# A change to a kernel

A Trainium2 kernel in raw Bass. Each change is traced through the code before it is run; then its result is given, and at the end why.

## The inputs

From the reference program:

~~~python
D_MODEL = 1024
BATCH = 1
SEQ = 1024
DEPTH = 1
HEAD_DIM = 64
FOX_HEADS = 8
FOX_WIDTH = FOX_HEADS * HEAD_DIM
MLSTM_HEADS = 8
MLSTM_QK_DIM = 32
MLSTM_V_DIM = 64
MLSTM_QK_WIDTH = MLSTM_HEADS * MLSTM_QK_DIM
MLSTM_V_WIDTH = MLSTM_HEADS * MLSTM_V_DIM
MIX_WIDTH = FOX_WIDTH + MLSTM_V_WIDTH
CONV_WIDTH = 4
FOX_BLOCK = 128
MLSTM_CHUNK = 64
SPLIT_WIDTHS = (FOX_WIDTH, FOX_WIDTH, FOX_WIDTH, FOX_HEADS,
                MLSTM_QK_WIDTH, MLSTM_QK_WIDTH, MLSTM_V_WIDTH,
                MLSTM_HEADS, MLSTM_HEADS, MLSTM_V_WIDTH)
IN_PROJ_WIDTH = sum(SPLIT_WIDTHS)
N_EXPERTS = 32
TOP_K = 4
D_EXPERT = D_MODEL
SWIGLU_ALPHA = 1.702
SWIGLU_LIMIT = 7.0
MOE_BLOCK = 128
NORM_EPS = 1e-5
kernel_name = "hymba_fox_mlstm_moe_layer"
_drawn_inputs = setup_inputs
def setup_inputs(seed: int = 0) -> dict:
    key = jax.random.key(seed)
    ks = jax.random.split(key, 20)
    n = jax.random.normal
    L = DEPTH
    return {
        "x": n(ks[0], (BATCH, SEQ, D_MODEL), jnp.float32),
        "attn_norm_w": 1.0 + 0.02 * n(ks[1], (L, D_MODEL), jnp.float32),
        "w_in": n(ks[2], (L, D_MODEL, IN_PROJ_WIDTH), jnp.float32) * D_MODEL ** -0.5,
        "fox_f_bias": 3.0 + 0.5 * n(ks[3], (L, FOX_HEADS), jnp.float32),
        "fox_q_norm_w": 1.0 + 0.02 * n(ks[4], (L, HEAD_DIM), jnp.float32),
        "fox_k_norm_w": 1.0 + 0.02 * n(ks[5], (L, HEAD_DIM), jnp.float32),
        "fox_out_norm_w": 1.0 + 0.02 * n(ks[6], (L, FOX_WIDTH), jnp.float32),
        "mlstm_conv_w": 0.5 * n(ks[7], (L, CONV_WIDTH, 2 * MLSTM_QK_WIDTH), jnp.float32),
        "mlstm_i_bias": 0.1 * n(ks[8], (L, MLSTM_HEADS), jnp.float32),
        "mlstm_f_bias": 3.0 + 0.5 * n(ks[9], (L, MLSTM_HEADS), jnp.float32),
        "mlstm_out_norm_w": 1.0 + 0.02 * n(ks[10], (L, MLSTM_V_WIDTH), jnp.float32),
        "w_out": n(ks[11], (L, MIX_WIDTH, D_MODEL), jnp.float32) * MIX_WIDTH ** -0.5,
        "moe_norm_w": 1.0 + 0.02 * n(ks[12], (L, D_MODEL), jnp.float32),
        "router_w": n(ks[13], (L, D_MODEL, N_EXPERTS), jnp.float32) * D_MODEL ** -0.5,
        "router_b": 0.01 * n(ks[14], (L, N_EXPERTS), jnp.float32),
        "expert_w_gate_up": n(ks[15], (L, N_EXPERTS, D_MODEL, 2 * D_EXPERT), jnp.float32) * D_MODEL ** -0.5,
        "expert_b_gate_up": 0.01 * n(ks[16], (L, N_EXPERTS, 2 * D_EXPERT), jnp.float32),
        "expert_w_down": n(ks[17], (L, N_EXPERTS, D_EXPERT, D_MODEL), jnp.float32) * D_EXPERT ** -0.5,
        "expert_b_down": 0.01 * n(ks[18], (L, N_EXPERTS, D_MODEL), jnp.float32),
    }
def setup_inputs(seed=0):
    import zlib
    import numpy as np
    out = dict(_drawn_inputs(seed))
    spreads = {}
    factors = {'mlstm_i_bias': 8.0, 'expert_b_gate_up': 8.0, 'expert_b_down': 8.0}
    for name, (base, spread) in spreads.items():
        noise = np.random.default_rng([zlib.crc32(name.encode()), seed]).standard_normal(out[name].shape)
        drawn = base * np.exp(spread * noise) if base else spread * noise
        out[name] = __import__('jax').numpy.asarray(drawn.astype(out[name].dtype))
    for name, factor in factors.items():
        out[name] = (out[name] * factor).astype(out[name].dtype)
    return out
~~~

## The kernel

This version passes the check below. Parts that the changes do not touch are left out, as marked.

~~~python
import math
import concourse.bass as bass
from concourse import mybir
P = 128
D = 1024
S = 1024
TT = S // P
KT = D // P
H = 8
HD = 64
QK = 32
AUG = HD + 2
SC = 2 * HD
VA = HD + 1
NE = 32
TOPK = 4
CH = 512
W_IN = 3096
EPS = 1e-5
ALPHA = 1.702
LIMIT = 7.0
NEG = -1e30
UN = 64
NW = 3 * UN
# ... lines 25 to 27 left out
NCH = 6
GU = 4
HC = CH // 2
C_FQ, C_FK, C_FV, C_FF, C_MQ, C_MV, C_MI, C_MF, C_MO = 0, 512, 1024, 1536, 1544, 2056, 2568, 2576, 2584
def layer_kernel(nc, A, out):
# ... lines 33 to 40 left out
    A_E = A_RAW + 48 * KB
# ... lines 42 to 44 left out
        def take(self, name, shape, dt=f32):
            n = 4
            for d in shape[1:]:
                n *= d
            t = nc.alloc_sbuf_tensor_at(name, shape, dt, offset=self.at)
            self.at += (n + 63) // 64 * 64
            assert self.at <= self.end, name
            return t
# ... lines 53 to 59 left out
    left = nc.sbuf_usable_end - A_E
    ext = Region(A_E, left)
    ident = ext.take("ident", [P, P])
    ones = ext.take("ones", [P, P])
    before = ext.take("before", [P, P])
# ... lines 65 to 95 left out
    bank_pairs = [nc.alloc_psum_tensor(f"banks{2 * i}_{2 * i + 1}", [P, 2 * CH], f32) for i in range(4)]
    ps = [bank_pairs[i // 2][:, (i % 2) * CH:(i % 2 + 1) * CH] for i in range(8)]
    def pair(i, n):
        return bank_pairs[i][:, 0:n]
# ... lines 100 to 126 left out
    def mm3(pe, o, lh, ll, rh, rl, start, stop):
        pe.matmul(o, lh, rh, start=start, stop=False)
        pe.matmul(o, lh, rl, start=False, stop=False)
        return pe.matmul(o, ll, rh, start=False, stop=stop)
# ... lines 131 to 153 left out
    def stage1():
        s_x = [sem("s1_x0"), sem("s1_x1")]
# ... lines 156 to 434 left out
    def stage2():
# ... lines 436 to 444 left out
        with nc.Block() as block:
# ... lines 446 to 496 left out
            def _(act):
# ... lines 498 to 500 left out
                def spread(t):
                    if t >= 2:
                        act.wait_ge(s_S, t - 1)
                    for h in range(H):
                        rows = slice(32 * (h % 4), 32 * (h % 4) + 32)
# ... lines 506 to 528 left out
            def _(dve):
# ... lines 530 to 563 left out
                for t in range(TT):
# ... lines 565 to 586 left out
                    for h in range(H):
                        j, g = h % 4, h // 4
                        rows, cols = slice(32 * j, 32 * j + 32), slice(j * VA, (j + 1) * VA)
# ... lines 590 to 692 left out
    def stage3():
# ... lines 694 to 701 left out
        with nc.Block() as block:
# ... lines 703 to 724 left out
            def _(pool):
# ... lines 726 to 742 left out
                def scale(t):
# ... lines 744 to 762 left out
            def _(act):
                act.activation(cneg[0:H], R[0:H], ACT.Copy, scale=-1.0).then_inc(s_cneg, 1)
                def turned(kind, i, g):
# ... lines 766 to 768 left out
                    if kind == "p":
# ... lines 770 to 773 left out
                        act.activation(PTS[:, slot % 4, 0, 0:w], b[:, 0:w * P].rearrange("p (j c) -> p j c", c=P), ACT.Copy).then_inc(s_hi, 1)
                    elif kind == "k":
                        act.activation(KA[:, 4 * g:4 * g + 4, tok(i)], b[:].rearrange("p (h c) -> p h c", h=4), ACT.Copy).then_inc(s_hi, 1)
                    else:
                        act.activation(QA[:, i % 2, 4 * g:4 * g + 4], b[:].rearrange("p (h c) -> p h c", h=4), ACT.Copy).then_inc(s_hi, 1)
                def values_hi(t):
                    act.wait_ge(s_vl[t % 2], 16 * (t // 2 + 1))
                    act.activation(VHL[:, t, :, 0], vraw[:, t % 2].rearrange("p (h d) -> p h d", h=H), ACT.Copy).then_inc(s_vhi, 1)
# ... lines 782 to 807 left out
            def _(dve):
                dve.tensor_copy(QB[HD:HD + 32].rearrange("p a h c -> p (a h c)"), bc(ones[HD:HD + 32, 0:1], [32, 2 * H * P])).then_inc(s_one, 1)
                dve.wait_ge(s_cneg, 1)
                dve.scalar_tensor_tensor(out=cneg2[0:H], in0=R[0:H], scalar=-1.0, in1=cneg[0:H].bitcast(f32), op0=ALU.mult, op1=ALU.subtract).then_inc(s_cneg, 1)
                def turned(kind, i, g):
# ... lines 813 to 815 left out
                    if kind == "p":
                        w = len(blocks_of(i // H, g))
                        at = PTS[:, PT_OF[kind, i, g] % 4]
                        dve.tensor_tensor(at[:, 1, 0:w], b[:, 0:w * P].rearrange("p (j c) -> p j c", c=P), at[:, 0, 0:w].bitcast(f32), ALU.subtract).then_inc(s_lo, 1)
                    elif kind == "k":
                        dve.tensor_tensor(KB_[0:HD, 4 * g:4 * g + 4, tok(i)], b[0:HD].rearrange("p (h c) -> p h c", h=4),
                                          KA[0:HD, 4 * g:4 * g + 4, tok(i)].bitcast(f32), ALU.subtract).then_inc(s_lo, 1)
                    else:
                        at = QA[HD:P, i % 2, 4 * g:4 * g + 4]
                        dve.tensor_tensor(at, b[HD:P].rearrange("p (h c) -> p h c", h=4), at.bitcast(f32), ALU.subtract).then_inc(s_lo, 1)
                def values_lo(t):
                    dve.wait_ge(s_vhi, t + 1)
                    dve.tensor_tensor(VHL[:, t, :, 1], vraw[:, t % 2].rearrange("p (h d) -> p h d", h=H), VHL[:, t, :, 0].bitcast(f32), ALU.subtract).then_inc(s_vlo, 1)
# ... lines 829 to 835 left out
                def outputs(t, g):
                    dve.wait_ge(s_pv, PT_OF["p", t * H + 4 * g + 3, t // 4] + 1)
                    dve.tensor_reduce(MIX[:, t, 4 * g * HD:(4 * g + 4) * HD].rearrange("p (h d) -> p h d", h=4),
                                      ps[6 + g].rearrange("p (h a d) -> p h d a", h=4, a=2), X, ALU.add).then_inc(s_o, 1)
# ... lines 840 to 845 left out
                def squares(t):
# ... lines 847 to 849 left out
                    dve.tensor_reduce(fsum[:, t % 2], osq[:].rearrange("p (h c) -> p h c", h=H), X, ALU.add).then_inc(s_fsum, 1)
# ... lines 851 to 964 left out
    def stage4():
# ... lines 966 to 968 left out
        s_wb, s_rw, s_x, s_st = s4("wb"), s4("rw"), [s4("x0"), s4("x1")], [s4("st0"), s4("st1")]
# ... lines 970 to 972 left out
        with nc.Block() as block:
            @block.sync
            def _(sp):
# ... lines 976 to 981 left out
                for t in range(TT + 1):
                    if t < TT:
                        if t >= 2:
                            sp.wait_ge(s_x1, t - 1)
                        sp.dma_start(xr[:, t % 2], x2[tok(t), :]).then_inc(s_x[t % 2], 16)
                    if t >= 1:
                        sp.wait_ge(s_x1, t)
                        sp.dma_start(dX1[tok(t - 1), :], x1[:, (t - 1) % 2]).then_inc(s_st[(t - 1) % 2], 16)
                        sp.wait_ge(s_h2, t)
                        sp.dma_start(dH2[tok(t - 1), :], h2[:, (t - 1) % 2]).then_inc(s_sh[(t - 1) % 2], 16)
                for i in range(2):
                    sp.wait_ge(s_st[i], 16 * TT // 2)
# ... lines 994 to 1002 left out
            def _(act):
                def mixed_hi(t):
# ... lines 1005 to 1007 left out
                    act.activation(XT[:, t % 2, 0].rearrange("p k c -> p (k c)"), pair(3, D), ACT.Copy).then_inc(s_mhi, 1)
                mixed_hi(0)
                for c in range(2):
                    for q in range(4):
                        act.wait_ge(s_raw[c][q], 16)
                        act.activation(WH[:, c, 2 * q:2 * q + 2], WRAW[:, c, 2 * q:2 * q + 2], ACT.Copy).then_inc(s_hi, 1)
                for t in range(TT + 1):
                    if t + 1 < TT:
                        mixed_hi(t + 1)
                    if t >= 1:
# ... lines 1018 to 1020 left out
                        act.activation(h2T[:].rearrange("p k c -> p (k c)"), pair(2, D), ACT.Copy).then_inc(s_h2T, 1)
# ... lines 1022 to 1027 left out
            def _(dve):
                def mixed_lo(t):
                    dve.wait_ge(s_mhi, t + 1)
                    dve.tensor_tensor(XT[:, t % 2, 1].rearrange("p k c -> p (k c)"), pair(3, D), XT[:, t % 2, 0].bitcast(f32).rearrange("p k c -> p (k c)"), ALU.subtract).then_inc(s_mlo, 1)
                mixed_lo(0)
                for c in range(2):
                    for q in range(4):
                        dve.wait_ge(s_hi, 4 * c + q + 1)
                        ks = slice(2 * q, 2 * q + 2)
                        dve.tensor_tensor(WL[:, c, ks], WRAW[:, c, ks], WH[:, c, ks].bitcast(f32), ALU.subtract).then_inc(s_w, 1)
                dve.wait_ge(s_wb, 16)
                dve.wait_ge(s_rw, 32)
                for t in range(TT):
# ... lines 1041 to 1043 left out
                    dve.wait_ge(s_x[t % 2], 16 * (t // 2 + 1))
                    if t >= 2:
                        dve.wait_ge(s_st[t % 2], 16 * (t // 2))
                        dve.wait_ge(s_ss, t - 1)
                    dve.tensor_tensor(x1[:, t % 2], xr[:, t % 2], pair(t % 2, D), ALU.add).then_inc(s_x1, 1)
# ... lines 1049 to 1054 left out
                    if t >= 1:
                        dve.wait_ge(s_l, t)
                        dve.tensor_tensor(logits[:, t - 1], ps[4][:, 0:NE], rb[:], ALU.add).then_inc(s_lg, 1)
                dve.wait_ge(s_l, TT)
                dve.tensor_tensor(logits[:, TT - 1], ps[4][:, 0:NE], rb[:], ALU.add).then_inc(s_lg, 1)
# ... lines 1060 to 1110 left out
    be = r5.take("be", [P, NE])
# ... lines 1112 to 1128 left out
    def stage5():
# ... lines 1130 to 1134 left out
        with nc.Block() as block:
            @block.sync
            def _(sp):
                sp.wait_ge(s_z, 1)
                sp.dma_start(dTok.rearrange("(s p) a -> s (p a)", p=UN), zrow[0:SBMAX + 2]).then_inc(s_zd, 16)
# ... lines 1140 to 1155 left out
                for i in range(2):
                    sp.dma_start(tokr[0:SBMAX, i * UN:(i + 1) * UN], units[i:i + SBMAX]).then_inc(s_tk, 16)
# ... lines 1158 to 1179 left out
            def _(dve):
# ... lines 1181 to 1184 left out
                dve.tensor_tensor(g4[:], m8[:, :, 0:TOPK], bc(m8[:, :, 0:1], [P, TT, TOPK]), ALU.subtract).then_inc(s_m, 1)
# ... lines 1186 to 1188 left out
                dve.tensor_reduce(selS[:], sel[:].rearrange("p (t k) e -> p t e k", k=TOPK), X, ALU.add).then_inc(s_sel, 1)
# ... lines 1190 to 1197 left out
                for j in range(1, S // UN):
                    link(dve.scalar_tensor_tensor(out=nb[:], in0=cnt, scalar=float(j * UN), in1=nb[:], op0=ALU.is_gt, op1=ALU.add))
                link(dve.tensor_tensor_scan(be[:], onesE[:], nb[:], 0.0, ALU.mult, ALU.add))
                link(dve.tensor_tensor(bs[:], be[:], nb[:], ALU.subtract))
                link(dve.scalar_tensor_tensor(out=rank[:], in0=bc(bs[:].unsqueeze(1), [P, TT, NE]), scalar=float(UN), in1=ps[0][:, 0:TT * NE].rearrange("p (t e) -> p t e", e=NE), op0=ALU.mult, op1=ALU.add))
                link(dve.tensor_tensor(rank[:], rank[:], tsum[:, 0:TT], ALU.add))
# ... lines 1204 to 1206 left out
                link(dve.tensor_reduce(posf[:], prod[:], X, ALU.add))
                dve.tensor_copy(pos[:], posf[:]).then_inc(s_pos, 1)
                link(dve.tensor_scalar(ns[:], nb[:], 0.0, None, ALU.is_gt))
                for j in range(3, S // UN, 3):
                    link(dve.scalar_tensor_tensor(out=ns[:], in0=nb[:], scalar=float(j), in1=ns[:], op0=ALU.is_gt, op1=ALU.add))
                link(dve.tensor_tensor_scan(se[:], onesE[:], ns[:], 0.0, ALU.mult, ALU.add))
                link(dve.tensor_scalar(le[:], se[:], srow[:, 0:1], None, ALU.is_le))
                link(dve.tensor_reduce(entf[:, 0:1], le[:], X, ALU.add))
                link(dve.tensor_scalar(entf[:, 0:1], entf[:, 0:1], float(NE - 1), None, ALU.min))
                link(dve.tensor_scalar(hot[:], iotaE[:], entf[:, 0:1], None, ALU.is_equal))
                link(dve.tensor_tensor(ns[:], ns[:], se[:], ALU.subtract))
                link(dve.scalar_tensor_tensor(out=ns[:], in0=ns[:], scalar=3.0, in1=bs[:], op0=ALU.mult, op1=ALU.add))
                link(dve.scalar_tensor_tensor(out=ns[:], in0=srow[:, 0:1].broadcast_to([P, NE]), scalar=3.0, in1=ns[:], op0=ALU.mult, op1=ALU.add))
                link(dve.tensor_tensor(ns[:], ns[:], hot[:], ALU.mult))
                link(dve.tensor_reduce(entf[:, 1:2], ns[:], X, ALU.add))
                link(dve.tensor_tensor(hot[:], be[:], hot[:], ALU.mult))
                link(dve.tensor_reduce(entf[:, 3:4], hot[:], X, ALU.add))
                link(dve.tensor_tensor(entf[:, 2:3], entf[:, 3:4], entf[:, 1:2], ALU.subtract))
# ... lines 1225 to 1228 left out
                dve.tensor_scalar(diag[:], ident[:, 0:SSB + 1], entf[:, 0:1], None, ALU.mult).then_inc(s_diag, 1)
                link(dve.memset(rowkey[:], -1.0))
                for g in range(4):
                    dve.tensor_scalar(rowkey[32 * g:32 * g + NE, g // 2:g // 2 + 1], srow[32 * g:32 * g + NE], -32.0 * g, None, ALU.add)
                dve.wait_ge(s_braw, 16 * 12)
                up = braw[0:64].rearrange("p (j g n) -> p j g n", j=3, g=2)[:, :, 1]
                dve.tensor_scalar(up, up, 1.0, None, ALU.add).then_inc(s_bt, 1)
                up = braw[64:128, HC:CH]
                dve.tensor_scalar(up, up, 1.0, None, ALU.add).then_inc(s_bt, 1)
                dve.wait_ge(s_bt, 2)
                dve.tensor_copy(btab[:], braw[:]).then_inc(s_bt, 1)
                dve.wait_ge(s_bt, 3)
                for at in (32, 96):
                    rows = slice(at, at + NE)
                    dve.tensor_tensor(btab[rows], braw[rows], btab[rows].bitcast(f32), ALU.subtract)
# ... lines 1244 to 1249 left out
                link(dve.tensor_reduce(gsum[:], g4[:], X, ALU.add))
# ... lines 1251 to 1260 left out
            def _(pe):
# ... lines 1262 to 1268 left out
                for g in range(2):
                    for i in range(2 * GU):
                        c, j = i // 2, i % 2
                        rows, at = slice(64 * (c // 3), 64 * (c // 3) + NE), (c % 3) * CH + g * HC + j * P
                        q, n = c // 3, 6 - 4 * (c // 3)
                        last = pe.transpose(ps[4 + q][:, (g * n + i % 6) * NE:(g * n + i % 6 + 1) * NE], braw[rows, at:at + P], ident[rows, rows])
                last.then_inc(s_bT, 1)
                pe.wait_ge(s_tk, 32)
                pe.transpose(ps[2][:, 0:SBMAX], tokr[0:SBMAX], ident[0:SBMAX, 0:SBMAX]).then_inc(s_tT, 1)
    w_gu = A["expert_w_gate_up"][0].rearrange("e (k p) n -> e p k n", p=P)
    w_dn = A["expert_w_down"][0].rearrange("e (k p) n -> e p k n", p=P)
    b_gu, b_dn = A["expert_b_gate_up"][0], A["expert_b_down"][0]
# ... lines 1281 to 1288 stand in the diff
    r6e = Region(ext.at, nc.sbuf_usable_end - ext.at)
    yb = r6e.take("yb", [P, 2, CH])
    btab = r6e.take("btab", [P, 3 * CH], f32r)
    hot_e = r6e.take("hot_e", [P, 2, P], f32r)
    r6t = Region(A_TR, 4 * KB)
    sg = r6t.take("sg", [P, 2, HC])
    qa = r6t.take("qa", [P, 2, HC])
    xg = r6e.take("xg", [P, 2, D])
# ... lines 1297 to 1301 left out
    HK = KT // 2
    TOP = ALPHA * LIMIT / (1.0 + math.exp(-ALPHA * LIMIT))
    s_raw = [nc.alloc_semaphore(f"s6_raw{i}") for i in range(3)]
    s_hi, s_w = nc.alloc_semaphore("s6_hi"), nc.alloc_semaphore("s6_w")
    def load(sp, c, e):
        for g in range(2):
            if c < GU:
                dst = RAW[:, c % 3, :, g * HC:(g + 1) * HC]
                src = w_gu[bass.ds(e, 1), :, :, g * D + c * HC:g * D + (c + 1) * HC]
            else:
                dst = RAW[:, c % 3, g * HK:(g + 1) * HK]
                src = w_dn[bass.ds(e, 1), :, g * HK:(g + 1) * HK, (c - GU) * CH:(c - GU + 1) * CH]
            sp.dma_start(dst, src.rearrange("a p k n -> p (a k) n")).then_inc(s_raw[c % 3], 16)
    def bias_of(c):
        if c < GU:
            return b_gu.rearrange("e (g n) -> e g n", g=2)[:, :, c * HC:(c + 1) * HC]
        return b_dn[:, (c - GU) * CH:(c - GU + 1) * CH]
    def bias_rows(rows, j, c):
        at = rows[:, j * CH:(j + 1) * CH]
        return at.rearrange("p (g n) -> p g n", g=2) if c < GU else at
    def split_hi(act, i, hf):
        ks = slice(hf * HK, (hf + 1) * HK)
        act.activation(VH[:, i, ks], RAW[:, i, ks], ACT.Copy).then_inc(s_hi, 1)
    def split_lo(dve, i, hf, rounded):
        dve.wait_ge(s_hi, rounded)
        ks = slice(hf * HK, (hf + 1) * HK)
        dve.tensor_tensor(VL[:, i, ks], RAW[:, i, ks], VH[:, i, ks].bitcast(f32), ALU.subtract).then_inc(s_w, 1)
    def stage6():
        def s6(n):
            return sem("s6_" + n)
        s_mm, s_ea, s_up = s6("mm"), s6("evict_act"), s6("up")
        s_waited = s6("waited")
        s_ic, s_xg, s_xT, s_xhi, s_x = s6("ic"), [s6("xg0"), s6("xg1")], s6("xT"), s6("xhi"), s6("x")
        s_a, s_aT, s_ahi, s_act = s6("a"), s6("aT"), s6("ahi"), s6("act")
        s_sg, s_clip = s6("sg"), s6("clip")
# ... lines 1337 to 1343 stand in the diff
            n = eng.value_load(nblk[0:1, 0:1], min_val=1, max_val=SSB)
            with eng.Fori(0, SSB) as s:
                with eng.If(s < n):
                    two = eng.value_load(tab[0:1, bass.ds(s, 1), 2:3], min_val=0, max_val=1)
# ... lines 1348 to 1354 left out
        with nc.Block() as block:
            @block.sync
            def _(sp):
                def wait(s_, value):
                    sp.wait_ge(s_, value)
                    sp.sem_inc(s_waited, 1)
# ... lines 1361 to 1365 left out
                def narrow(s):
                    e, en, fb = begin(s)
                    for c in range(NCH):
                        wait(s_w, s * N2 + (2 * (c + 2) + 2))
                        load(sp, (c + 5) % NCH, e if c == 0 else en)
                        if c >= GU:
                            wait(s_ea, s * N2 + (2 * c + 6))
                            for q in range(2):
                                at = (c - GU) * CH + q * HC
                                sp.dma_start(dY[bass.ds(fb * UN, P), at:at + HC], yb[:, c % 2, q * HC:(q + 1) * HC]).then_inc(s_st[c % 2], 16)
                def wide(s):
                    e, en, fb = begin(s)
                    for c in range(NCH):
                        wait(s_w, s * N2 + (2 * (c + 2) + 2))
# ... lines 1380 to 1386 stand in the diff
                for j in range(2):
                    sp.dma_start(dY[0:P, j * CH:(j + 1) * CH], yb[:, j]).then_inc(s_st[j], 16)
                for c in range(2):
                    sp.wait_ge(s_w, 2 * c + 2)
                    load(sp, c + 3, e0)
                n = superblocks(sp, narrow, wide)
                for i in range(3):
                    wait(s_raw[i], n * 64 + (64 if i < 2 else 32))
                for i in range(2):
                    wait(s_st[i], n * 32 + 16)
            @block.gpsimd
            def _(pool):
                def wait(s_, value):
                    pool.wait_ge(s_, value)
                    pool.sem_inc(s_waited, 1)
                def gather():
                    for h in range(2):
                        m = height(h)
                        pool.indirect_dma_start(xg[0:m, h], None, dH2, bass.IndirectOffsetOnAxis(ap=icur[0:m, 2 * h:2 * h + 1], axis=0)).then_inc(s_xg[h], 16)
                def biases(at, e, count):
                    pool.tensor_copy(bcur[:], btT[:, :, :, bass.ds(e, 1)].rearrange("p g i a -> p g (i a)")).then_inc(s_bcur, 1)
                    pool.tensor_copy(ecur[:], expert[:, at]).then_inc(s_ecur, 1)
                    wait(s_ecur, count)
                    pool.tensor_scalar(hot_e[:], bc(rowkey[:].unsqueeze(2), [P, 2, P]), ecur[:, 0:1], None, ALU.is_equal).then_inc(s_hot, 1)
                def begin(s):
                    fb = pool.value_load(tab[0:1, bass.ds(s + 1, 1), 1:2], min_val=0, max_val=SBMAX - 1)
                    en = pool.value_load(tab[0:1, bass.ds(s + 1, 1), 0:1], min_val=0, max_val=NE - 1)
                    wait(s_xT, s * 2 + 2)
                    wait(s_xg[1], s * 16 + 16)
                    pool.tensor_copy(icur[:], idxall[:, bass.ds(fb, 3)]).then_inc(s_ic, 1)
                    wait(s_ic, s + 2)
                    gather()
                    return en
                def narrow(s):
                    en = begin(s)
                    wait(s_bu, s + 1)
                    biases(bass.ds(s + 1, 1), en, s + 2)
                def wide(s):
                    en = begin(s)
                    for i in range(G2):
                        b = i % 2
                        wait(s_up, s * G2 + (i + 1))
                        wait(s_a, s * G2 + (2 + max(0, i - 1)))
                        pool.tensor_scalar(u1[:, b, 0:NW], zz[:, b, 1], LIMIT + 1.0, 1.0 - LIMIT, ALU.min, ALU.max).then_inc(s_clip, 1)
                    wait(s_bu, s + 1)
# ... lines 1432 to 1436 left out
                biases(slice(0, 1), e0, 1)
                n = superblocks(pool, narrow, wide)
                wait(s_xg[0], n * 16 + 16)
                wait(s_xg[1], n * 16 + 16)
# ... lines 1441 to 1455 stand in the diff
                def round_next(s, c, late=None):
                    act.wait_ge(s_mm, s * N2 + (2 * c + 2))
                    act.wait_ge(s_raw[c % 3], s * 64 + 32 * ((c + 3) // 3 + 1))
                    split_hi(act, c % 3, 0)
# ... lines 1460 to 1462 left out
                def narrow(s):
                    begin(s)
                    act.sem_inc(s_sg, G2)
                    for c in range(NCH):
# ... lines 1467 to 1470 left out
                        act.wait_ge(s_mm, s * N2 + (2 * c + 2))
                        if c < GU:
                            act.wait_ge(s_a, s * G2 + (2 + max(0, c - 1) * 2))
                            act.activation(sg[:, c % 2], ps[2 * (c % 2)][:, 0:HC], ACT.Silu, scale=ALPHA).then_inc(s_ea, 2)
                        else:
                            act.wait_ge(s_st[c % 2], s * 32 + 16)
                            act.activation(yb[:, c % 2], ps[2 * (c % 2)], ACT.Copy).then_inc(s_ea, 2)
                        if c == GU - 1:
                            round_next(s, c, lambda: act_hi(s, GU - 1))
                        else:
                            round_next(s, c)
# ... lines 1482 to 1487 stand in the diff
                        act.activation(lo2[:, b, 0], ps[2 * b][:, NW:2 * NW], ACT.Identity, bias=bcur[:, 0, i:i + 1])
                        act.activation(lo2[:, b, 1], ps[2 * b + 1][:, NW:2 * NW], ACT.Identity, bias=bcur[:, 1, i:i + 1]).then_inc(s_ea, 1)
                        if i >= 1:
                            pair_hi(s, i - 1)
                        act.wait_ge(s_up, s * G2 + (i + 1))
                        act.activation(sg[:, b, 0:NW], zz[:, b, 0], ACT.Silu, scale=ALPHA).then_inc(s_sg, 1)
                        if i == G2 - 1:
                            pair_hi(s, i)
                        if b == 1:
# ... lines 1497 to 1506 stand in the diff
                act.activation(warm[:], onec[:], ACT.Silu).then_inc(s_warm, 1)
                superblocks(act, narrow, wide)
# ... lines 1509 to 1531 stand in the diff
                            tokens_lo(c - GU, s * 2 + (c - GU + 3))
                        if 1 <= c < GU:
                            act_lo(s, c - 1)
                        if c != GU - 1:
                            second_half(s, c)
                        if c < GU:
                            dve.wait_ge(s_ea, s * N2 + (2 * c + 6))
                            dve.wait_ge(s_a, s * G2 + (2 + max(0, c - 1) * 2))
                            dve.tensor_scalar(u1[:, b], ps[2 * b][:, HC:CH], LIMIT + 1.0, 1.0 - LIMIT, ALU.min, ALU.max).then_inc(s_up, 2)
                            dve.wait_ge(s_up, s * G2 + (2 * c + 2))
                            dve.scalar_tensor_tensor(out=qa[:, b], in0=sg[:, b], scalar=TOP, in1=u1[:, b], op0=ALU.min, op1=ALU.mult).then_inc(s_a, 2)
                        if c == GU - 1:
                            second_half(s, c)
                            act_lo(s, c)
                        first_half(s, c)
                def wide(s):
# ... lines 1548 to 1554 stand in the diff
                        dve.wait_ge(s_sg, s * G2 + (i + 1))
                        dve.scalar_tensor_tensor(out=qa[:, b, 0:NW], in0=sg[:, b, 0:NW], scalar=TOP, in1=u1[:, b, 0:NW], op0=ALU.min, op1=ALU.mult).then_inc(s_a, 1)
                        if i == G2 - 1:
                            pair_lo(s, i)
                        if b == 0:
                            second_half(s, i // 2)
                        else:
                            first_half(s, i // 2)
# ... lines 1563 to 1573 stand in the diff
            @block.tensor
            def _(pe):
                def tokens(h, arrived, taken=None):
                    m = height(h)
                    pe.wait_ge(s_xg[h], arrived)
# ... lines 1579 to 1593 stand in the diff
                def turned(s, c):
                    pe.wait_ge(s_a, s * G2 + (2 + (c + 1) * 2))
                    pe.wait_ge(s_act, s * G2 + (2 + max(0, c - 1) * 2))
                    for j in range(2):
                        last = pe.transpose(ps[4 + c % 2][:, j * P:(j + 1) * P], qa[:, c % 2, j * P:(j + 1) * P], ident[:])
                    last.then_inc(s_aT, 2)
                def begin(s):
                    pe.wait_ge(s_x, s * 2 + 2)
# ... lines 1602 to 1637 stand in the diff
                            if j == 0 and k % HK == 0:
                                pe.wait_ge(s_w, s * N2 + (2 * c + 1 + k // HK))
                            for g in range(2):
# ... lines 1641 to 1672 stand in the diff
    yk = r7.take("yk", [P, YR, TOPK, D])
    acc = r7.take("acc", [P, TT, D])
    def stage7():
        def s7(n):
            return sem("s7_" + n)
        s_x, s_k, s_a, s_o = [s7("x0"), s7("x1")], [s7(f"y{i}") for i in range(YR)], s7("acc"), s7("out")
        with nc.Block() as block:
            @block.sync
            def _(sp):
                for t in range(TT):
                    if t >= 2:
                        sp.wait_ge(s_x[t % 2], 16 * (t // 2))
                    sp.dma_start(acc[:, t], dX1[tok(t), :]).then_inc(s_x[t % 2], 16)
# ... lines 1686 to 1697 left out
            def _(dve):
                for t in range(TT):
                    dve.wait_ge(s_x[t % 2], 16 * (t // 2 + 1))
                    dve.wait_ge(s_k[t % YR], 16 * TOPK * (t // YR + 1))
                    for k in range(TOPK):
                        dve.scalar_tensor_tensor(out=acc[:, t], in0=yk[:, t % YR, k], scalar=g4[:, t, k:k + 1], in1=acc[:, t],
                                                 op0=ALU.mult, op1=ALU.add).then_inc(s_a, 1)
# ... lines 1705 to 1725 left out
~~~

## The check

Each version is built for the chip and then run in the instruction-level simulator with its race detector on. The run must end, and the outputs must be finite and agree with the reference within bounds. A version can fail by a data race, a semaphore race, a deadlock, NaN or inf, wrong values, a read of memory that it has not written, or a refusal by the build. The simulator fills memory that was never written with NaN and refuses most reads of bytes that still belong to an earlier tile. The race detector takes semaphore waits and drains, with what follows from them, as order. Queue order serves between TensorE's matmuls and transposes, except in the row-tile case below; on another engine it does not order a compute instruction's write after an earlier compute instruction's read, whatever the distance. It also counts as data races, when nothing orders them, two engines on one PSUM bank and 32-partition quadrant, reads included; two matmuls from different row tiles of one tiling mode into one bank and quadrant; and two Pool instructions in which different Q7 cores both read or both write the same 16 partitions, the cores being counted from each operand's start partition. A wait on an engine's compute instruction covers its earlier compute instructions. Most reads of SBUF or PSUM bytes last written under another tensor's name are refused, padding included.

## Change 1, to the kernel above

~~~diff
--- before.py
+++ after.py
@@ -1281,8 +1281,8 @@
     r6 = Region(A_X, 128 * KB)
     VH = r6.take("VH", [P, 3, KT, CH], f32r)
     VL = r6.take("VL", [P, 3, KT, CH], f32r)
-    T2 = r6.take("T2", [P, 2, KT, NW], f32r)
-    A2 = r6.take("A2", [P, 2, KT, NW], f32r)
+    T2 = r6.take("T2", [P, KT, 2 * NW], f32r)
+    A2 = r6.take("A2", [P, KT, 2 * NW], f32r)
     lo2 = r6.take("lo2", [P, 2, 2, NW])
     zz = r6.take("zz", [P, 2, 2, NW])
     u1 = r6.take("u1", [P, 2, HC])
@@ -1337,7 +1337,12 @@
         s_ecur, s_hot, s_bcur, s_bu = s6("expert_now"), s6("hot"), s6("bias_now"), s6("bias_used")
         s_st, s_y0, s_warm = [s6("st0"), s6("st1")], s6("y0"), s6("warm")
         held.extend([*s_raw, s_hi, s_w])
+        s_yl = s6("left_rows")
         G2, N2 = 2 * GU, 2 * NCH
+        HI, LO = (slice(0, P), slice(P, NW)), (slice(NW + UN, 2 * NW), slice(NW, NW + UN))
+        HI_ALL, LEFT = slice(0, NW), slice(P, 2 * P)
+        yfold = lo2[0:UN].rearrange("p b g n -> p (b g n)")[:, 0:CH]
+        token_bank = (pair(3, KT * P), ps[4])
         def height(h):
             return P if h == 0 else UN
         def superblocks(eng, narrow, wide):
@@ -1380,7 +1385,10 @@
                         load(sp, (c + 5) % NCH, e if c == 0 else en)
                         if c >= GU:
                             for h in range(2):
-                                wait(s_ea, s * N2 + (2 * c + h + 5))
+                                if h == 0:
+                                    wait(s_ea, s * N2 + (2 * c + 5))
+                                else:
+                                    wait(s_yl, s * 2 + (c - GU + 3))
                                 sp.dma_start(dY[bass.ds(fb * UN + h * P, height(h)), (c - GU) * CH:(c - GU + 1) * CH], yb[0:height(h), h]).then_inc(s_st[h], 16)
                 e0 = sp.value_load(tab[0:1, 0, 0:1], min_val=0, max_val=NE - 1)
                 sp.wait_ge(s_y0, 1)
@@ -1441,15 +1449,14 @@
             @block.scalar
             def _(act):
                 def tokens_hi(h, count):
-                    m = height(h)
                     act.wait_ge(s_xT, count)
-                    act.activation(T2[:, 0, :, h * P:h * P + m], pair(3, KT * m).rearrange("p (k c) -> p k c", k=KT), ACT.Copy).then_inc(s_xhi, 1)
+                    act.activation(T2[:, :, HI[h]], token_bank[h].rearrange("p (k c) -> p k c", k=KT), ACT.Copy).then_inc(s_xhi, 1)
                 def act_hi(s, c):
                     act.wait_ge(s_aT, s * G2 + (c + 1) * 2)
-                    act.activation(A2[:, 0, 2 * c:2 * c + 2, 0:P], ps[4 + c % 2][:, 0:HC].rearrange("p (k c) -> p k c", k=2), ACT.Copy, scale=1.0 / ALPHA).then_inc(s_ahi, 2)
+                    act.activation(A2[:, 2 * c:2 * c + 2, HI[0]], ps[4 + c % 2][:, 0:HC].rearrange("p (k c) -> p k c", k=2), ACT.Copy, scale=1.0 / ALPHA).then_inc(s_ahi, 2)
                 def pair_hi(s, i):
                     act.wait_ge(s_a, s * G2 + (2 + i + 1))
-                    act.activation(A2[:, 0, i], qa[:, i % 2, 0:NW], ACT.Copy, scale=1.0 / ALPHA).then_inc(s_ahi, 1)
+                    act.activation(A2[:, i, HI_ALL], qa[:, i % 2, 0:NW], ACT.Copy, scale=1.0 / ALPHA).then_inc(s_ahi, 1)
                 def begin(s):
                     act.wait_ge(s_warm, s + 1)
                     act.activation(warm[:], onec[:], ACT.Silu).then_inc(s_warm, 1)
@@ -1482,6 +1489,7 @@
                 def wide(s):
                     begin(s)
                     act.wait_ge(s_bcur, s + 1)
+                    act.wait_ge(s_yl, s * 2 + 2)
                     for i in range(G2):
                         b = i % 2
                         act.wait_ge(s_mm, s * N2 + (i + 1))
@@ -1497,10 +1505,12 @@
                             round_next(s, i // 2)
                     for c in range(GU, NCH):
                         tokens_hi(c - GU, s * 2 + (c - GU + 3))
-                        for h in range(2):
-                            act.wait_ge(s_mm, s * N2 + (2 * c + h + 1))
-                            act.wait_ge(s_st[h], s * 32 + (32 if c > GU else 16))
-                            act.activation(yb[0:height(h), h], ps[2 * (c % 2) + h][0:height(h)], ACT.Copy).then_inc(s_ea, 1)
+                        act.wait_ge(s_mm, s * N2 + (2 * c + 1))
+                        act.wait_ge(s_st[0], s * 32 + (32 if c > GU else 16))
+                        act.activation(yb[:, 0], ps[2 * (c % 2)], ACT.Copy).then_inc(s_ea, 1)
+                        act.wait_ge(s_mm, s * N2 + (2 * c + 2))
+                        act.wait_ge(s_yl, s * 2 + (c - GU + 2))
+                        act.activation(yfold, ps[2 * (c % 2) + 1][UN:2 * UN], ACT.Copy).then_inc(s_ea, 1)
                         round_next(s, c)
                 tokens_hi(0, 1)
                 tokens_hi(1, 2)
@@ -1509,23 +1519,26 @@
             @block.vector
             def _(dve):
                 def tokens_lo(h, count):
-                    m = height(h)
                     dve.wait_ge(s_xhi, count)
-                    dve.tensor_tensor(T2[:, 1, :, h * P:h * P + m], pair(3, KT * m).rearrange("p (k c) -> p k c", k=KT), T2[:, 0, :, h * P:h * P + m].bitcast(f32), ALU.subtract).then_inc(s_x, 1)
+                    dve.tensor_tensor(T2[:, :, LO[h]], token_bank[h].rearrange("p (k c) -> p k c", k=KT), T2[:, :, HI[h]].bitcast(f32), ALU.subtract).then_inc(s_x, 1)
                 def act_lo(s, c):
                     dve.wait_ge(s_ahi, s * G2 + (c + 1) * 2)
-                    dve.scalar_tensor_tensor(out=A2[:, 1, 2 * c:2 * c + 2, 0:P], in0=ps[4 + c % 2][:, 0:HC].rearrange("p (k c) -> p k c", k=2), scalar=1.0 / ALPHA,
-                                             in1=A2[:, 0, 2 * c:2 * c + 2, 0:P].bitcast(f32), op0=ALU.mult, op1=ALU.subtract).then_inc(s_act, 2)
+                    dve.scalar_tensor_tensor(out=A2[:, 2 * c:2 * c + 2, LO[0]], in0=ps[4 + c % 2][:, 0:HC].rearrange("p (k c) -> p k c", k=2), scalar=1.0 / ALPHA,
+                                             in1=A2[:, 2 * c:2 * c + 2, HI[0]].bitcast(f32), op0=ALU.mult, op1=ALU.subtract).then_inc(s_act, 2)
                 def pair_lo(s, i):
                     dve.wait_ge(s_ahi, s * G2 + (i + 1))
-                    dve.scalar_tensor_tensor(out=A2[:, 1, i], in0=qa[:, i % 2, 0:NW], scalar=1.0 / ALPHA,
-                                             in1=A2[:, 0, i].bitcast(f32), op0=ALU.mult, op1=ALU.subtract).then_inc(s_act, 1)
+                    for h in range(2):
+                        last = dve.scalar_tensor_tensor(out=A2[:, i, LO[h]], in0=qa[:, i % 2, HI[h]], scalar=1.0 / ALPHA,
+                                                        in1=A2[:, i, HI[h]].bitcast(f32), op0=ALU.mult, op1=ALU.subtract)
+                    last.then_inc(s_act, 1)
                 def second_half(s, c):
                     split_lo(dve, (c + 2) % 3, 1, s * N2 + (2 * (c + 2) + 2))
                 def first_half(s, c):
                     split_lo(dve, c % 3, 0, s * N2 + (2 * (c + 3) + 1))
                 def narrow(s):
                     dve.sem_inc(s_clip, G2)
+                    dve.wait_ge(s_yl, s * 2 + 2)
+                    dve.sem_inc(s_yl, 2)
                     for c in range(NCH):
                         b = c % 2
                         if c >= GU:
@@ -1548,7 +1561,9 @@
                     for i in range(G2):
                         b = i % 2
                         dve.wait_ge(s_ea, s * N2 + (i + 5))
-                        dve.tensor_tensor(zz[:, b], bank_pairs[b].rearrange("p (g n) -> p g n", g=2)[:, :, 0:NW], lo2[:, b], ALU.add).then_inc(s_up, 1)
+                        sums = bank_pairs[b].rearrange("p (g n) -> p g n", g=2)
+                        dve.tensor_tensor(zz[:, b, :, HI[0]], sums[:, :, HI[0]], lo2[:, b, :, UN:NW], ALU.add)
+                        dve.tensor_tensor(zz[:, b, :, HI[1]], sums[:, :, HI[1]], lo2[:, b, :, 0:UN], ALU.add).then_inc(s_up, 1)
                         if i >= 1:
                             pair_lo(s, i - 1)
                         dve.wait_ge(s_clip, s * G2 + (i + 1))
@@ -1563,11 +1578,15 @@
                     for c in range(GU, NCH):
                         tokens_lo(c - GU, s * 2 + (c - GU + 3))
                         second_half(s, c)
+                        dve.wait_ge(s_ea, s * N2 + (2 * c + 6))
+                        dve.wait_ge(s_st[1], s * 32 + (32 if c > GU else 16))
+                        dve.tensor_tensor(yb[0:UN, 1], ps[2 * (c % 2) + 1][0:UN], yfold, ALU.add).then_inc(s_yl, 1)
                         first_half(s, c)
                 dve.memset(yb[:], 0.0).then_inc(s_y0, 1)
                 dve.sem_inc(s_a, 2)
                 dve.sem_inc(s_ea, 4)
                 dve.sem_inc(s_act, 2)
+                dve.sem_inc(s_yl, 2)
                 tokens_lo(0, 1)
                 tokens_lo(1, 2)
                 superblocks(dve, narrow, wide)
@@ -1579,15 +1598,19 @@
                     if taken is not None:
                         pe.wait_ge(s_x, taken)
                         pe.sem_inc(s_waited, 1)
-                    per = CH // m
                     for k in range(KT):
-                        last = pe.transpose(ps[6 + k // per][:, (k % per) * m:(k % per + 1) * m], xg[0:m, h, k * P:(k + 1) * P], ident[0:m, 0:m])
+                        last = pe.transpose(token_bank[h][:, k * m:(k + 1) * m], xg[0:m, h, k * P:(k + 1) * P], ident[0:m, 0:m])
                     last.then_inc(s_xT, 1)
-                def product(s, o, c, m, left, ks):
+                def product(s, o, c, left, ks):
                     for k in ks:
                         if k % HK == 0:
                             pe.wait_ge(s_w, s * N2 + (2 * c + 1 + k // HK))
-                        last = mm3(pe, o, left[:, 0, k, m], left[:, 1, k, m], VH[:, c % 3, k], VL[:, c % 3, k], False, k == KT - 1)
+                        last = mm3(pe, o, left[:, k, HI[0]], left[:, k, LO[0]], VH[:, c % 3, k], VL[:, c % 3, k], False, k == KT - 1)
+                    return last
+                def left_product(o, c, ks):
+                    for k in ks:
+                        pe.matmul(o, A2[:, k, LEFT], VL[:, c % 3, k], start=k == 0, stop=False)
+                        last = pe.matmul(o, A2[:, k, LEFT], VH[:, c % 3, k], start=False, stop=k == KT - 1)
                     return last
                 def bias_in(o, c, m):
                     return pe.matmul(o, hot_e[:, c // 3, 0:m], btab[:, (c % 3) * CH:(c % 3 + 1) * CH], start=True, stop=False)
@@ -1602,36 +1625,36 @@
                     pe.wait_ge(s_hot, s + 1)
                 def narrow(s):
                     begin(s)
-                    rows = slice(0, P)
                     for c in range(NCH):
                         if c >= GU:
-                            tokens(c - GU, s * 16 + 32, s * 2 + (c - GU + 2))
+                            tokens(c - GU, s * 16 + 32, s * 2 + 2)
                         pe.wait_ge(s_ea, s * N2 + (2 * c + 2))
                         if c >= 2:
                             pe.wait_ge(s_up, s * G2 + 2 * (c - 1))
                         o = ps[2 * (c % 2)]
                         biased = bias_in(o, c, P)
                         if c < GU:
-                            product(s, o, c, rows, T2, range(KT)).then_inc(s_mm, 2)
+                            product(s, o, c, T2, range(KT)).then_inc(s_mm, 2)
                             if c >= 1:
                                 turned(s, c - 1)
                         elif c == GU:
                             pe.wait_ge(s_act, s * G2 + (2 + (GU - 2) * 2))
-                            product(s, o, c, rows, A2, range(HK))
+                            product(s, o, c, A2, range(HK))
                             turned(s, GU - 1)
                             pe.wait_ge(s_act, s * G2 + (2 + (GU - 1) * 2))
-                            product(s, o, c, rows, A2, range(HK, KT - 2))
+                            product(s, o, c, A2, range(HK, KT - 2))
                             pe.wait_ge(s_act, s * G2 + (2 + G2))
-                            product(s, o, c, rows, A2, range(KT - 2, KT)).then_inc(s_mm, 2)
+                            product(s, o, c, A2, range(KT - 2, KT)).then_inc(s_mm, 2)
                         else:
                             biased.then_inc(s_bu, 1)
-                            product(s, o, c, rows, A2, range(KT)).then_inc(s_mm, 2)
+                            product(s, o, c, A2, range(KT)).then_inc(s_mm, 2)
                 def wide(s):
                     begin(s)
                     for i in range(G2):
                         c, j = i // 2, i % 2
                         if i < 2:
                             pe.wait_ge(s_ea, s * N2 + (2 * i + 2))
+                            pe.wait_ge(s_yl, s * 2 + (i + 1))
                         else:
                             pe.wait_ge(s_up, s * G2 + (i - 1))
                         for k in range(KT):
@@ -1641,32 +1664,34 @@
                                 o = ps[2 * j + g]
                                 col = slice(g * HC + j * P, g * HC + (j + 1) * P)
                                 if k == KT - 1:
-                                    pe.matmul(o[:, 0:NW], VL[:, c % 3, k, col], T2[:, 0, k], start=False, stop=False)
-                                last = pe.matmul(o[:, 0:2 * NW].rearrange("p (a n) -> p a n", a=2), VH[:, c % 3, k, col], T2[:, :, k], start=k == 0, stop=k == KT - 1)
+                                    pe.matmul(o[:, HI_ALL], VL[:, c % 3, k, col], T2[:, k, HI_ALL], start=False, stop=False)
+                                last = pe.matmul(o[:, 0:2 * NW], VH[:, c % 3, k, col], T2[:, k], start=k == 0, stop=k == KT - 1)
                                 if k < KT - 1:
-                                    pe.matmul(o[:, 0:NW], VL[:, c % 3, k, col], T2[:, 0, k], start=False, stop=False)
+                                    pe.matmul(o[:, HI_ALL], VL[:, c % 3, k, col], T2[:, k, HI_ALL], start=False, stop=False)
                         last.then_inc(s_mm, 1)
                     pe.sem_inc(s_aT, G2)
                     for c in range(GU, NCH):
-                        tokens(c - GU, s * 16 + 32, s * 2 + (c - GU + 2))
+                        tokens(c - GU, s * 16 + 32, s * 2 + 2)
                         pe.wait_ge(s_up, s * G2 + (c - GU + 7))
-                        for h in range(2):
-                            m = height(h)
-                            o = ps[2 * (c % 2) + h][0:m]
-                            biased = bias_in(o, c, m)
-                            if c == NCH - 1 and h == 1:
-                                biased.then_inc(s_bu, 1)
-                            if c == GU and h == 0:
-                                pe.wait_ge(s_act, s * G2 + (2 + HK))
-                                product(s, o, c, slice(0, m), A2, range(HK))
-                                for k in range(HK, KT):
-                                    pe.wait_ge(s_act, s * G2 + (2 + k + 1))
-                                    last = product(s, o, c, slice(0, m), A2, [k])
-                            else:
-                                last = product(s, o, c, slice(h * P, h * P + m), A2, range(KT))
-                            last.then_inc(s_mm, 1)
+                        o = ps[2 * (c % 2)]
+                        bias_in(o, c, P)
+                        if c == GU:
+                            pe.wait_ge(s_act, s * G2 + (2 + HK))
+                            product(s, o, c, A2, range(HK))
+                            for k in range(HK, KT):
+                                pe.wait_ge(s_act, s * G2 + (2 + k + 1))
+                                last = product(s, o, c, A2, [k])
+                        else:
+                            last = product(s, o, c, A2, range(KT))
+                        last.then_inc(s_mm, 1)
+                        o = ps[2 * (c % 2) + 1]
+                        left_product(o, c, range(KT - 1))
+                        biased = pe.matmul(o[0:UN], hot_e[:, c // 3, 0:UN], btab[:, (c % 3) * CH:(c % 3 + 1) * CH], start=False, stop=False)
+                        if c == NCH - 1:
+                            biased.then_inc(s_bu, 1)
+                        left_product(o, c, [KT - 1]).then_inc(s_mm, 1)
                 tokens(0, 16)
-                tokens(1, 16, 1)
+                tokens(1, 16)
                 superblocks(pe, narrow, wide)
     YR = 4
     r7 = Region(A_X, 128 * KB)
~~~

### Trace

**Step 1. The hunks in order.**
- T2 and A2 become `[P, KT, 2*NW]`, the same size as before.
- New semaphore `s_yl`; new slices HI, LO, LEFT; `yfold` aliases `lo2[0:64]`; `token_bank = (ps[6..7], ps[4])`.
- SP: the wide store of rows h=1 waits on `s_yl`.
- ACT: new T2/A2 slices; a wait on `s_yl` at the start of `wide`; the down copy of the left rows becomes rows 64..127 of the odd bank into `yfold`.
- DVE: new slices; `pair_lo` and `zz` each become two instructions; `yb[0:UN, 1]` is made by an add; `s_yl` gets 2 at the start and 2 per narrow trip.
- PE: `tokens` uses the new banks and waits `s*2 + 2`; `product` drops an argument; `left_product` is new; the bias for left rows moves to mid group.

**Step 2. Column layout.** NW=192, UN=64. HI[0]=0:128, HI[1]=128:192, LO[1]=192:256, LO[0]=256:384, LEFT=128:256. The four tile 0:384 and LEFT is HI[1] then LO[1]. `tokens_hi` and `tokens_lo` for h=0,1 fill all of T2. `pair_hi` fills A2 0:192 and `pair_lo` the other 192. All of it is written before a wide read.

**Step 3. Gate arithmetic.** `last = pe.matmul(o[:, 0:2 * NW], VH..., T2[:, k], start=k == 0` puts hi·VH in 0:192 and lo·VH in 192:384; 384 columns fit one bank. The VL term adds to 0:192. The last k issues VL first and then the stop. `lo2` takes 192:384, so its columns 0:64 belong to the left tokens and 64:192 to the first 128. `zz[:, b, :, HI[0]]` adds `lo2[..., UN:NW]` and HI[1] adds `lo2[..., 0:UN]`: matched. Each add has one PSUM input, [P,2,128] or [P,2,64].

**Step 4. Left-row product.** The stationary LEFT gives output rows 0..63 from hi and 64..127 from lo, each times VL+VH. The sum of the two halves is the wanted product with a harmless lo·VL term. Does the bias survive? The start at k=0 on all 128 rows clears the bits of the bank and sets them as it writes; the bias matmul onto `o[0:UN]` with start=False comes after k=6, so it adds, as the Trainium skill's PSUM page says of a set bit. It lands only in rows 0..63, so it is counted once. All contractions use 128 partitions, hence no second row tile.

**Step 5. Waits missing from `left_product`.** It has no `s_w` or `s_act` wait. In each trip `product` on the same chunk precedes it: that waits on both halves of `s_w` and, at c=4, on `s_act` up to `2 + k + 1` = 10, every `pair_lo`. The inc sits on the second `pair_lo` instruction and covers the first; HI comes through `s_ahi`. The weights are not overwritten early either: `round_next` waits `s_mm` 2c+2, the inc of the left product.

**Step 6. `s_yl` values.** Only DVE increments it: 2 at the start, then per trip 2 (narrow) or 1+1 (wide). Trip s starts from 2s+2. SP waits 2s+3 at c=4 and 2s+4 at c=5, the two sums. ACT `yfold` waits 2s+2, then 2s+3, the previous fold read. PE at i=0 waits 2s+1, the read of ps[1] in trip s-1, and at i=1 2s+2, the read of ps[3]. Can the narrow `sem_inc` overtake an add? `dve.wait_ge(s_yl, s * 2 + 2)` precedes it. At s=0 the 2 meets every opening wait.

**Step 7. `yfold` over `lo2`.** It covers lo2[0:64] for b=0 and part of b=1. The last readers are the `zz` adds of i=6 and 7; ACT passed `s_up` s*8+8 at i=7, and that inc is on the second add, which covers the first. In the next trip, ACT's `lo2` write follows `act.wait_ge(s_yl, s * 2 + 2)`, after the last fold read. The name is the same tensor. Reading partitions 64..127 and writing 0..63 keeps 64 lanes at aligned starts; the DVE add then has its PSUM input and SBUF input both starting at partition 0.

**Step 8. Down banks.** `s_ea` starts at 4; eight gate trips make 12, so c=4 gives 13 (ps[0]) and 14 (fold). SP's 2c+5=13 and DVE's 2c+6=14 agree. ACT reads rows 64..127 of ps[1] and DVE rows 0..63 after that. PE meanwhile writes ps[2], ps[3], ps[4]: other banks. Narrow trips write only ps[0] and ps[2] of the four.

**Step 9. ps[4] shared with `turned`.** In narrow, `turned` for c=0,2 writes ps[4]; `tokens(1)` writes it at c=5. Are its readers finished? At c=4 PE waits `s_act` 2+(GU-1)*2=8, `act_lo(2)`, then 10. In the other direction, `turned(s, 0)` follows `begin`, which waits `s_x` 2s+2, both `tokens_lo` of the previous round. The weaker `s*2 + 2` for h=1 suffices, because ps[4] no longer shares with h=0. In the prologue, h=0 and h=1 touch different banks.

Stage 5 also uses ps[4], and its readers are left out. Nothing printed shows the block boundary failing to close them.

**Step 10. T2 and A2 overwrites.** T2 is rewritten after `s_xT`, whose transposes follow the gate matmuls; the TensorE page says matmuls complete in program order. A2 is rewritten after `s_a` of this trip, which rests on this trip's `s_mm`, behind the last trip's down products.

**Step 11. `yb` and deadlock.** DVE's `s_st[1]` wait: 32s+16 at c=4 is every earlier store, 32s+32 at c=5 is the c=4 store. For c=4, DVE `second_half` needs `round_next(3)`, already issued; then ACT's fold needs only PE, whose chunks 4 and 5 were split by i=7. ACT then runs `round_next(4)`, releasing `first_half(4)`. Its chunk 7 was loaded at SP trip c=2. SP's c=5 `s_w` wait is `second_half(5)`, after the c=4 sum. No cycle.

**Step 12. DVE and Pool neighbours.** `qa[b]` at trip i overwrites what `pair_lo(i-2)` read. DVE passes `s_clip` i+1, which Pool raises after `s_up` i+1, whose add is issued after that `pair_lo`; both its instructions are covered. `s_bu` still rises once per wide trip, on the c=5 left bias, after every earlier `hot_e` read.

**Step 13. Weighing.** No fault found. The riskiest new access is `yfold` over live `lo2`, closed by `act.wait_ge(s_up, s * G2 + (i + 1))` on one side and the new `s_yl` waits on the other; second is ps[4], closed by the `s_act` waits at c == GU. What remains open is left-out lines and builder rules. The forecast is a pass.

Verdict before the run: it passes the check (chance of passing: 85 in 100).

### Result

The version passed the check. It also gave the right result on a Trainium2 chip.

## Why change 1 passed

A near version failed with a semaphore race:

~~~text
SemaphoreRace: DVE (I-9109) increments semaphore 129:s6_left_rows from 6 to 8 and is not ordered after SP (I-8103)'s wait for it >= 6, which can be met by DVE (I-9102) (incremented it to 6) and also by this update: on hardware the wait may pass after either.
~~~

From that version to this one:

~~~diff
--- before.py
+++ after.py
@@ -1538,4 +1538,5 @@
                 def narrow(s):
                     dve.sem_inc(s_clip, G2)
+                    dve.wait_ge(s_yl, s * 2 + 2)
                     dve.sem_inc(s_yl, 2)
                     for c in range(NCH):
~~~

The riskiest place is `s_yl`, because it is raised in two ways. In `wide`, `.then_inc(s_yl, 1)` rides on the add that writes `yb[0:UN, 1]`. In `narrow`, `dve.sem_inc(s_yl, 2)` only tops up the count and follows no work. SP stores the left rows on `wait(s_yl, s * 2 + (c - GU + 3))`, which is 6 only for s=1, c=5.

In the near version the message has a DVE increment from 6 to 8 that can also meet SP's wait for 6. That increment is likely the `sem_inc` of `narrow(2)`, and I-9102 likely the add at c=5 of `wide(1)`. If the top-up ran while that add was in flight, 5 would become 7, and SP could store `yb` before it was written.

Here `dve.wait_ge(s_yl, s * 2 + 2)` waits for 6 at s=2, so the add has completed before the top-up. The rule is in the message. The PSUM skill page agrees: an increment attached to an engine instruction fires on its completion, while sequencer instructions wait only for dispatch.

Among wide trips no such wait is needed. Each later add waits on `s_st[1]`, which SP's store raises after SP's wait.

The trace in hindsight. Step 6 decided it: it asked whether the narrow `sem_inc` can overtake an add, and named the wait that stops it.

Recounted: `s_yl` stands at 2s+2 when trip s opens; `s_ea` gives 13 and 14 at c=4; `s_act` reaches 10; `s_st[1]` is 32s+16 and then 32s+32.

Step 9 left stage 5's readers of ps[4] open, and step 11 relies on the second half of `round_next`, whose lines are left out. The pass settles both for the simulator. The chip run showed a right result, not every possible timing.

To carry over. When a branch tops up a semaphore with a bare `sem_inc` to match increments attached to engine instructions in the other branch, check that the engine first waits for the count those instructions reach, or that the top-up is otherwise ordered after those increments or after the waits they meet.
